# A change to a kernel

A Trainium2 kernel in raw Bass. Each change is traced through the code before it is run; then its result is given, and at the end why.

## The inputs

From the reference program:

~~~python
D_MODEL = 1024
BATCH = 1
SEQ = 512
DEPTH = 2
CHUNK = 64
Q_BLOCK = 128
N_A_LAYERS = DEPTH // 2
N_B_LAYERS = DEPTH - N_A_LAYERS
A_HEADS = 8
A_HEAD_DIM = D_MODEL // (2 * A_HEADS)
B_HEADS = 16
B_HEAD_DIM = D_MODEL // B_HEADS
LEFT_CHUNKS = 8
BAND_CHUNKS = LEFT_CHUNKS + 1
MAX_REL_DIST = 256
D_FF = -(-8 * D_MODEL // (3 * 256)) * 256
ROPE_THETA = 10000.0
LN_EPS = 1e-5
SUBLN_EPS = 1e-5
DEEPNORM_ALPHA = (2 * DEPTH) ** 0.25
DEEPNORM_BETA = (8 * DEPTH) ** -0.25
N_META = 16
EPS = 1e-6
HG_HEADS = 4
HG_DIM = 128
HG_WIDTH = HG_HEADS * HG_DIM
RET_HEADS = 4
RET_DK = 32
RET_DV = 64
RET_QK_WIDTH = RET_HEADS * RET_DK
RET_V_WIDTH = RET_HEADS * RET_DV
ROPE_BASE = 10000.0
LRU_WIDTH = 256
LRU_BLOCKS = 4
LRU_BLOCK = LRU_WIDTH // LRU_BLOCKS
LRU_CONV = 4
LRU_C = 8.0
D_MIX = HG_WIDTH + RET_V_WIDTH + LRU_WIDTH
IN_COLS = sum(IN_SIZES)
IN_SPLITS = tuple(int(s) for s in np.cumsum(IN_SIZES)[:-1])
D_FF_2 = 2816
FFN_CONV = 3
_drawn_inputs = setup_inputs
def setup_inputs(seed=0):
    out = dict(first_inputs(seed))
    for name, value in second_inputs(seed + 1).items():
        if name != "x":
            out[name + "_2"] = value
    return out
def setup_inputs(seed=0):
    import zlib
    import numpy as np
    out = dict(_drawn_inputs(seed))
    spreads = {}
    factors = {'a_subln_g': 4.776,
     'b_rel_bias': 4.545,
     'hg_lb_logits_2': 8.0,
     'hg_norm_g_2': 4.875,
     'ret_norm_g_2': 6.869,
     'lru_gate_a_b_2': 64.0,
     'lru_gate_i_b_2': 33.25,
     'norm_ffn_g_2': 2.955,
     'ffn_conv_b_2': 5.587,
     'final_norm_g_2': 8.014,
     'lru_conv_b_2': 5.985}
    for name, (base, spread) in spreads.items():
        noise = np.random.default_rng([zlib.crc32(name.encode()), seed]).standard_normal(out[name].shape)
        drawn = base * np.exp(spread * noise) if base else spread * noise
        out[name] = __import__('jax').numpy.asarray(drawn.astype(out[name].dtype))
    for name, factor in factors.items():
        out[name] = (out[name] * factor).astype(out[name].dtype)
    return out
~~~

## The kernel

This version passes the check below. Parts that the changes do not touch are left out, as marked.

~~~python
import math
from contextlib import ExitStack
import numpy as np
import concourse.bass as bass
from concourse import mybir
D = 1024
T = 528
META = 16
FF = 2816
NF = FF // 128
ALPHA = 4.0 ** 0.25
RAW = 3
# ... lines 13 to 51 left out
        w = f"m_in{l}"
        widest(w, 1024)
        for h in range(4):
            for c in (1536, 0, 512):
                cols(w, c + 128 * h)
        cols(w, 2816)
        cols(w, 2944)
        wide(w, 2304)
        for c in (2560, 2048, 2176, 3072, 3200, 2688):
            cols(w, c)
        for m in range(8):
            cols(f"m_out{l}", 128 * m)
        ffn(f"g_in{l}", f"g_out{l}")
    return plan
def param_columns():
    at, n = {}, 0
    for name, k in (("ln_g", 32), ("ln_b", 32), ("subln", 1), ("lam", 256), ("nmix", 16), ("nffn", 16),
                    ("nfin", 8), ("lb", 8), ("hgn", 2), ("retn", 2), ("lcw", 16), ("lcb", 4), ("gab", 4),
                    ("gib", 4), ("lru", 4), ("fcw", 264), ("fcb", 88)):
        at[name] = n
        n += k
# ... lines 73 to 81 stand in the diff
            yield from flatten(x)
    elif w is not None:
# ... lines 84 to 98 stand in the diff
def build(nc, wts, xT, mT, pp, cst, cstm, tA, tR, dt_h, biasT, gates, out):
    F = mybir.dt.float32
    R = mybir.dt.float32r
    U8 = mybir.dt.uint8
    ALU = mybir.AluOpType
    ACT = mybir.ActivationFunctionType
    AX = mybir.AxisListType
    plan = unit_plan()
    pc, npp = param_columns()
    pe, act, dve, pool, sp = (Queue(n) for n in ("pe", "act", "dve", "pool", "sp"))
    ctx = ExitStack()
    with ctx:
        def sb(name, shape, dt=F, c=ctx):
            return c.enter_context(nc.sbuf_tensor(name, shape, dt))
        X = sb("X", [128, 8, T])
        XH = sb("XH", [128, 8, T], R)
        XL = sb("XL", [128, 8, T], R)
        raw = sb("raw", [128, RAW, 2048])
        WH = sb("WH", [128, NS, 1024], R)
        WL = sb("WL", [128, NS, 1024], R)
        PP = sb("PP", [128, npp])
        C = sb("C", [128, CN])
        rstd = sb("rstd", [128, T])
        small = sb("small", [128, 64])
        lbvs = [sb(f"lbv{l}", [128, 32]) for l in range(2)]
        P = ctx.enter_context(nc.psum_tensor("P", [128, 4096], F))
        sems = {n: ctx.enter_context(nc.semaphore("s_" + n)) for n in ("pe", "act", "dve", "pool")}
        raw_sem = [ctx.enter_context(nc.semaphore(f"s_raw{i}")) for i in range(RAW)]
        out_sem = ctx.enter_context(nc.semaphore("s_out"))
        nload = [0]
        issue = {"sp": nc.sync.dma_start, "act": nc.scalar.dma_start, "pool": nc.gpsimd.dma_start}
# ... lines 130 to 136 stand in the diff
        ones_mean = C[:, CM:CM + 128]
        ones_head = C[:, CG:CG + 128]
        ones_ret = C[:, CB:CB + 128]
        perm_a = C[:, CPA:CPA + 128]
        perm_r = C[:, CPR:CPR + 128]
        mask_uv = sb("mask_uv", [1, 192], mybir.dt.bfloat16)
        mask_u = mask_uv[:, 0:128]
        mask_v = mask_uv[:, 128:192]
        eps5 = C[:, CE:CE + 1]
        eps6 = C[:, CE + 1:CE + 2]
        def par(name, i, n=1):
            return PP[:, pc[name] + i:pc[name] + i + n]
        ld_x = [load(act, X[:, k, META:T], xT[:, k, :]) for k in range(8)]
        ld_c = load(pool, C[:, :], cst)
        ld_p = load(pool, PP[:, :], pp)
        ld_m = load(pool, X[:, :, 0:META], mT)
        bank_free = [[] for _ in range(8)]
        mask_ready = [pool(do(nc.gpsimd.memset, mask_uv[:, 0:64], 1.0)),
                      pool(do(nc.gpsimd.memset, mask_uv[:, 64:128], 0.0)),
                      pool(do(nc.gpsimd.memset, mask_uv[:, 128:192], NEG))]
# ... lines 157 to 164 left out
        def release(banks, *toks):
            for b in banks:
                bank_free[b] = list(toks)
# ... lines 168 to 174 left out
        def load_chunks(upto):
            while st["load"] <= upto and 2 * st["load"] < len(plan):
# ... lines 177 to 179 left out
                t = sp(do(nc.sync.dma_start, raw[:, s, 0:n], wts[c, :, 0:n]),
                       raw_done.get(c - RAW))
                t.sem, t.val = raw_sem[s], 16 * (c // RAW + 1)
                raw_tok[c] = t
                st["load"] += 1
        def convert(u):
            c, s = u // 2, u % NS
            load_chunks(c)
            a = length(u - 1) if u % 2 else 0
            n = length(u)
            src = raw[:, c % RAW, a:a + n]
            th = act(do(nc.scalar.activation, WH[:, s, 0:n], src, ACT.Copy), raw_tok[c], pe_done.get(u - NS))
            if st["share"] and u % 2:
                tl = pool(do(nc.gpsimd.tensor_tensor, WL[:, s, 0:n], src, WH[:, s, 0:n].bitcast(F), ALU.subtract), th)
            else:
                tl = dve(do(nc.vector.tensor_tensor, WL[:, s, 0:n], src, WH[:, s, 0:n].bitcast(F), ALU.subtract), th)
            conv[u] = [th, tl]
            raw_done.setdefault(c, []).append(tl)
        def need(u):
            while st["conv"] <= u:
                convert(st["conv"])
                st["conv"] += 1
        def run_ahead():
            while st["conv"] < min(len(plan), st["cur"] + NS):
# ... lines 204 to 217 stand in the diff
        def until(condition):
            while not condition():
                step()
        class Lanes:
# ... lines 222 to 228 stand in the diff
                        yield from self.tasks[n].pop(0)
                        self.done[n] += 1
                    else:
                        yield
            def wait(self, pairs):
                until(lambda: min(self.done) >= pairs)
            def finish(self):
# ... lines 236 to 249 stand in the diff
            kt = 0
            total = sum(plan[u][2] for u in units)
            for u in units:
                need(u)
                s = u % NS
                wt = conv[u]
                for k in range(plan[u][2]):
                    for i, (wb, xb) in enumerate(((WL, xh), (WH, xl), (WH, xh))):
                        for a, c0, c1 in segs:
                            first = kt == 0 and i == 0
                            lastm = kt == total - 1 and i == 2
                            t = pe(do(nc.tensor.matmul, P[:, a:a + c1 - c0], wb[:, s, 128 * k:128 * k + 128],
                                            xb[:, kt, c0 - lo_col:c1 - lo_col], start=first, stop=lastm),
                                   w0, wt, xready[kt])
                            w0, wt = None, None
                    kt += 1
                    tick()
                pe_done[u] = t
                st["cur"] = u
                run_ahead()
            return t
        def products(us, xh, xl, xready, regions, lo_col=0):
            need(us[-1])
            toks = [None] * len(us)
            wr = [take(r[2]) + conv[u] for u, r in zip(us, regions)]
            for k in range(8):
                for n, (u, (_, segs, _)) in enumerate(zip(us, regions)):
# ... lines 277 to 283 left out
                tick()
            for u, t in zip(us, toks):
# ... lines 286 to 289 left out
        def widest_product(tiles, banks, xready):
            w0 = take(banks)
            for n in range(4):
# ... lines 293 to 295 left out
                for kk in range(2):
                    k = 2 * n + kk
                    for (c0, c1), b in zip(tiles, banks):
# ... lines 299 to 303 left out
                    for _ in tiles:
                        tick()
# ... lines 306 to 309 left out
        def begin_tiles(us, xh, xl, xready, regions, k1, lo_col=0):
            need(us[-1])
            wr = [take(r[2]) + conv[u] for u, r in zip(us, regions)]
            for k in range(k1):
                for n, (u, r) in enumerate(zip(us, regions)):
                    part_tile(u, xh, xl, xready, r, k, lo_col, wr[n])
                    wr[n] = None
                    tick()
        def part_tile(u, xh, xl, xready, region, k, lo_col, waits):
            for i, (wb, xb) in enumerate(((WL, xh), (WH, xl), (WH, xh))):
                for a, c0, c1 in region[1]:
                    t = pe(do(nc.tensor.matmul, P[:, a:a + c1 - c0], wb[:, u % NS, 128 * k:128 * k + 128],
                              xb[:, k, c0 - lo_col:c1 - lo_col], start=(k == 0 and i == 0), stop=(k == 7 and i == 2)),
                           waits, xready[k])
            return t
        def end_tile(u, xh, xl, xready, region, k1, lo_col=0):
            for k in range(k1, 8):
                t = part_tile(u, xh, xl, xready, region, k, lo_col, None)
                tick()
            pe_done[u] = t
            st["cur"] = u
            run_ahead()
            return t
        def wide_product(u, tiles, region_of, consume, xready):
            need(u + 1)
            for n, (c0, c1) in enumerate(tiles):
                o, banks = region_of(n)
                w0 = take(banks)
                for k in range(8):
                    s, kk = (u + k // 4) % NS, k % 4
                    for i, (xb, wb) in enumerate(((XL, WH), (XH, WL), (XH, WH))):
                        t = pe(do(nc.tensor.matmul, o, xb[:, k, c0:c1], wb[:, s, 256 * kk:256 * kk + 256],
# ... lines 342 to 348 stand in the diff
            run_ahead()
        unit = [0]
        def units(n):
            u = unit[0]
            unit[0] += n
            return list(range(u, u + n))
        def ones_sum(m, src, region, first, last, waits, lo_col=0):
            ap, segs, banks = region
            for a, c0, c1 in segs:
                t = pe(do(nc.tensor.matmul, P[:, a:a + c1 - c0], m, src[:, c0 - lo_col:c1 - lo_col],
                                                             start=first, stop=last), waits)
            return t
        def inv_root(dst, src, eps, waits):
            a = act(do(nc.scalar.activation, dst, src, ACT.Ln, bias=eps), waits)
            return a, act(do(nc.scalar.activation, dst, dst, ACT.Exp, scale=-0.5), a)
        def split(src, h, l, waits, hw):
            th = act(do(nc.scalar.activation, h, src, ACT.Copy), waits, hw)
            tl = dve(do(nc.vector.tensor_tensor, l, src, h.bitcast(F), ALU.subtract), th, waits, hw)
            return th, tl
        tmp = [sb(f"tmp{i}", [128, T]) for i in range(4)]
        tmp_free = [[] for _ in range(4)]
# ... lines 370 to 387 left out
        def residual_ln(l, j, tiles):
# ... lines 389 to 410 left out
            for m in range(8):
# ... lines 412 to 414 left out
                s = act(do(nc.scalar.activation, q[:, C1], X[:, m, C1], ACT.Square), c, fr)
# ... lines 416 to 423 left out
            for m in range(8):
                i, q, fr = temp()
                a = dve(do(nc.vector.tensor_tensor, q[:, C1], X[:, m, C1], rstd[:, C1], ALU.mult), te, cen[m], fr)
                h = feeds and act(do(nc.scalar.activation, XH[:, m, C1], q[:, C1], ACT.Identity,
                                     bias=PP[:, b0 + m:b0 + m + 1], scale=PP[:, g0 + m:g0 + m + 1]), a, x_read)
                f = act(do(nc.scalar.activation, X[:, m, C1], q[:, C1], ACT.Identity, bias=PP[:, b0 + m:b0 + m + 1],
# ... lines 430 to 440 left out
        def phase_fence():
            return [q.last for q in (pe, act, dve)]
# ... lines 443 to 464 left out
        def rope_tile(region, t, dst, dst_free, scale, table, perm, C0, prm_region):
            while len(soon) > 1:
                soon.pop(0)()
# ... lines 468 to 471 left out
            a = act(do(nc.scalar.activation, q[:, 0:n], region[0], ACT.Copy, scale=scale), t, qraw_free[i])
# ... lines 473 to 489 left out
        def decays(l):
# ... lines 491 to 506 left out
            lam = par("lru", 2 * l, 2)
# ... lines 508 to 530 left out
        def transposes(i, src, aT, bank, waits, afree):
            w = take([bank]) + waits
# ... lines 533 to 535 left out
            v = act(do(nc.scalar.activation, aT[:, 0:i + 1, 128 * i:128 * i + 128],
                                           P[:, 512 * bank:512 * bank + 128 * (i + 1)].rearrange("p (j c) -> p j c", c=128),
                                           ACT.Copy), t, afree)
            release([bank], v)
            return t, v
        def attn_a(h, g, lane, qk_ready, v_ready):
            b0 = 2 + 2 * lane
            Q, K, V = QT[g % 2], KT[g % 2], VN
# ... lines 544 to 549 left out
            for i in range(4):
# ... lines 551 to 570 left out
                yield
                yield
# ... lines 573 to 575 left out
                yield
# ... lines 577 to 580 left out
                                               aT[:, j, 128 * j:512], start=(j == 0), stop=(j == 3)), w)
            aT_free[lane] = [t]
            att_last[lane] = t
            att_of.setdefault(g, []).append(t)
            yield
            i1, q, fr = temp()
            s = act(do(nc.scalar.activation, q[:, 0:512], P[:, o:o + 512], ACT.Square), t, fr)
            yield
            t_ms = pe(do(nc.tensor.matmul, P[:, 512 * b0:512 * b0 + 512], ones_head, q[:, 0:512], start=True, stop=True),
                      s, take([b0]))
            yield
            a, b = inv_root(q[:, 0:512], P[:, 512 * b0:512 * b0 + 512], eps5, [t_ms])
            release([b0], a)
            n = dve(do(nc.vector.scalar_tensor_tensor, q[:, 0:512], P[:, o:o + 512], small[:, 3:4], q[:, 0:512],
                                                     ALU.mult, ALU.mult), b, g8)
            release([b0 + 1], n)
            th, tl = split(q[:, 0:512], OH[:, h, :], OL[:, h, :], [n], None)
            tmp_free[i1] = [th, tl]
            o_ready[h] = [th, tl]
        att_last = [None, None]
# ... lines 601 to 607 stand in the diff
                for j in range(2):
                    n = 2 * part + j
                    if early and n < 3:
                        r, t = one(n), early[n]
                    else:
                        r = one(n % 2)
                        t = product(units(1), XH, XL, xr, r)
                    if n == 0 and g >= 2:
                        lanes.wait(g - 1)
                        qk_free[g % 2] = att_of[g - 2]
                    ready.append(rope_tile(r, t, dst[g % 2][:, j, :], qk_free[g % 2], 0.125 if part == 0 else 1.0,
                                           cosA, perm_a, (META, T), one(6)))
            while soon:
                soon.pop(0)()
            if g % 2 == 0:
                t = widest_product(nat, (0, 1, 6, 7), xr)
                lanes.wait(g)
                vt = []
                for n, bk in enumerate((0, 1, 6, 7)):
                    v = act(do(nc.scalar.activation, VN[:, n, :], P[:, 512 * bk:512 * bk + 512], ACT.Copy), t, att_last)
                    release([bk], v)
                    vt.append(v)
            for n in range(2):
# ... lines 631 to 637 stand in the diff
        residual_ln(0, 0, lambda m, r: end_tile(us[m], OH, OL, o_ready, r, 6, META) if m < 3 else
                    product(units(1), OH, OL, o_ready, r, lo_col=META))
        ph.close()
        def swiglu(l):
            ph = ExitStack()
            fence = phase_fence()
            HH = sb(f"HH{l}", [128, NF, 512], R, ph)
            HL = sb(f"HL{l}", [128, NF, 512], R, ph)
            hr = []
            early = products(units(3), XH, XL, xr, [one(0), one(1), one(2)])
            def tile(n):
                if n == 5 + 2 * l:
                    decays(l)
                r = one(n % 4)
                return r, early[n] if n < 3 else product(units(1), XH, XL, xr, r)
            for m in range(NF):
                rg, tg = tile(2 * m)
                i, q, fr = temp()
                a = act(do(nc.scalar.activation, q[:, 0:512], rg[0], ACT.Silu), tg, fr)
                release(rg[2], a)
                ru, tu = tile(2 * m + 1)
# ... lines 659 to 685 left out
        def attn_b(tile, g, lane, qk_ready, v_ready):
            b0 = 2 + 2 * lane
            Q, K, V = QB[g % 2], KB_[g % 2], VB
# ... lines 689 to 694 left out
            for half in range(2):
# ... lines 696 to 700 left out
                for i in range(4):
# ... lines 702 to 715 left out
                    yield
                    yield
                    t, v = transposes(i, p, aT, b0, [c], aT_free[lane])
                    pr_free[lane] = [t]
                    ev.append(v)
                    yield
                bt_free[slot] = [c]
                o = 512 * (b0 + 1)
                w = take([b0 + 1]) + ev + v_ready
                for j in range(4):
                    t = pe(do(nc.tensor.matmul, P[s0:s0 + 64, o + 128 * j:o + 512],
                                                          V[:, j, vc + s0:vc + s0 + 64],
                                                          aT[:, j, 128 * j:512], start=(j == 0), stop=(j == 3)), w)
                aT_free[lane] = [t]
                yield
                oe.append(t)
            att_last[lane] = t
            att_of.setdefault(g, []).append(t)
            ob = oB[lane]
            a = act(do(nc.scalar.activation, ob[:, :], P[:, o:o + 512], ACT.Copy), oe, ob_free[lane])
            release([b0 + 1], a)
            th, tl = split(ob[:, :], OH2[:, tile, :], OL2[:, tile, :], [a], fence)
            ob_free[lane] = [th, tl]
            o_ready[tile] = [th, tl]
# ... lines 740 to 746 stand in the diff
                for j in range(2):
                    n = 2 * part + j
                    if early and n < 3:
                        r, t = one(n), early[n]
                    else:
                        r = one(n % 2)
                        t = product(units(1), XH, XL, xr, r)
                    if n == 0 and g >= 2:
                        lanes.wait(g - 1)
                        qk_free[g % 2] = att_of[g - 2]
                    a = act(do(nc.scalar.activation, dst[g % 2][:, j, :], r[0], ACT.Copy, scale=0.125 if part == 0 else 1.0), t, qk_free[g % 2])
                    release(r[2], a)
                    ready.append(a)
            if g % 2 == 0:
                t = widest_product(nat, (0, 1, 6, 7), xr)
                lanes.wait(g)
                vt = []
                for n, bk in enumerate((0, 1, 6, 7)):
                    v = act(do(nc.scalar.activation, VB[:, n, :], P[:, 512 * bk:512 * bk + 512], ACT.Copy), t, fence, att_last)
                    release([bk], v)
                    vt.append(v)
            for n in range(2):
# ... lines 769 to 775 stand in the diff
        residual_ln(1, 0, lambda m, r: end_tile(us[m], OH2, OL2, o_ready, r, 6, META) if m < 3 else
                    product(units(1), OH2, OL2, o_ready, r, lo_col=META))
        ph.close()
        swiglu(1)
        squares = {}
        def add_square(m):
            i, q, fr = temp()
            squares[m] = (i, q, act(do(nc.scalar.activation, q[:, :], X[:, m, :], ACT.Square), x_done[m], fr))
        def sum_square(m):
            i, q, s = squares.pop(m)
            ms = two(3)
            t = ones_sum(ones_mean, q, ms, m == 0, m == 7, [s, ld_c] + (take(ms[2]) if m == 0 else []))
            tmp_free[i] = [t]
            squares["all"] = t
        def rms(g0, final=False):
            ms = two(3)
            if not final:
                need(st["cur"] + NS)
            a, b = inv_root(rstd[:, :], ms[0], eps6, [squares.pop("all"), rstd_free])
            release(ms[2], a)
            for m in range(8):
# ... lines 797 to 799 left out
                if final:
                    tok = load(sp, out[:, m, :], q[:, C1], n)
# ... lines 802 to 822 left out
        def mixer(l):
# ... lines 824 to 834 left out
            Qs = (Q0, rstd)
            G2 = sb(f"hG2{l}", [128, T], F, ph)
            tab = sb(f"tab{l}", [128, 2, T], F, ph)
            dec = [sb(f"dec{l}{i}", [128, T], F, ph) for i in range(2)]
            gw = sb(f"gw{l}", [128, 4, 128], F, ph)
            LX = sb(f"LX{l}", [128, 2, T + 3], F, ph)
            ld_mask = load(pool, maskw[:, :], cstm, fence)
            ld_tab = load(pool, tab[:, :, :], tR, fence)
            ld_gw = load(pool, gw[:, :, :], gates[l, :, :, :], fence)
            first = {}
            def fr(name):
                if name in first:
                    return first[name]
                return fence
            lb_ready, sp_ready = layer_const[l]
            lbv = lbvs[l]
            sc_zero = pool(do(nc.gpsimd.memset, SC[:, :], 0.0), fence)
            sm_zero = pool(do(nc.gpsimd.memset, SM[:, :], 0.0), fence)
            lx_zero = pool(do(nc.gpsimd.memset, LX[:, :, 0:3], 0.0), fence)
            first["SC"] = [sc_zero]
# ... lines 855 to 861 stand in the diff
            vi_ready, vr_ready = [], []
            def nat5_region(n):
                b = 2 * (n % 2) + (n // 2) % 2
                return P[0:(16 if n == 0 else 128), 512 * b:512 * b + 256], [b]
            def keep(dst, c0, lst):
                def f(n, o, t):
                    k = 16 if n == 0 else 128
                    v = act(do(nc.scalar.activation, dst[0:k, n, c0:c0 + 256], o, ACT.Copy), t, fence)
                    lst.append(v)
                    return [v]
                return f
            def out_split(src, k, waits, ti):
                th, tl = split(src, GH[:, k, :], GL[:, k, :], waits, fence)
                if ti is not None:
                    tmp_free[ti] = [th, tl]
                g_ready[k] = [th, tl]
                return [th, tl]
            g_ready = [None] * 8
            def segments(c0, c1):
                return [(a, b) for a, b in ((c0, min(c1, 264)), (max(c0, 264), c1)) if a < b]
# ... lines 882 to 886 left out
            def hgrn(h, toks):
                zA, zK, zQ, zG = toks
                Q = Qs[h % 2]
                Gb = (G, G2)[h % 2]
                now = {"A": zA, "B": pool(do(nc.gpsimd.memset, B[:, :], 1.0), fr("B"))}
                scd = SC[:, 0:2560].rearrange("p (j c) -> p j c", c=640)[:, :, 0:128]
                done = []
                def prep(lev):
                    if lev < 0:
                        return Q, K, [zQ, zK]
# ... lines 897 to 899 left out
                    if lev < 2:
                        d1 = dve(do(nc.vector.tensor_tensor, qa[:, :], Q[:, :], A[:, :], ALU.mult), now["A"], zQ, qb_free[b])
                    else:
                        d1 = dve(do(nc.vector.tensor_tensor, QAv[:, :, 1, :], Qv[:, :, 1, :], Av[:, :, 1, :], ALU.mult),
                                 now["A"], zQ, qb_free[b])
                    if lev == 0:
                        kb, d2 = K, zK
                    elif lev < 3:
                        d2 = dve(do(nc.vector.tensor_tensor, kb[:, :], K[:, :], B[:, :], ALU.mult), now["B"], zK, qb_free[b])
                    else:
                        d2 = dve(do(nc.vector.tensor_tensor, KBv[:, :, 0, :], Kv[:, :, 0, :], Bv[:, :, 0, :], ALU.mult),
                                 now["B"], zK, qb_free[b])
# ... lines 912 to 921 left out
                for lev in range(-1, 7):
# ... lines 923 to 944 left out
                    yield
                dense = []
                for lev, blocks in ((7, ((0, 128, 256), (2, 384, 512))), (8, ((0, 256, 512), (1, 256, 512)))):
# ... lines 948 to 965 left out
                    for js, c0, c1, oo in evs:
                        v = act(do(nc.scalar.activation, SC[:, 512 * js + c0:512 * js + c1], P[:, oo:oo + c1 - c0], ACT.Copy),
# ... lines 968 to 970 left out
                    yield
                t = pe(do(nc.tensor.matmul, P[0:16, 512 * 5:512 * 6], KBs[1][:, 0:16], QAs[1][:, META:T], start=True, stop=True),
                       d1, d2, take([5]))
                v = act(do(nc.scalar.activation, SM[:, META:T], P[0:16, 512 * 5:512 * 6], ACT.Copy), t, fr("SM"))
                release([5], v)
                dense.append(v)
                qb_free[1] = [t]
                acc = done
                yield
                first["A"] = first["B"] = first["K"] = first[f"Q{h % 2}"] = [d1, d2, t]
                reg = two(3)
                w = take(reg[2]) + dense + acc + vi_ready
                o = 1024 * 3 + 248
                for a, b in segments(0, T):
                    t = pe(do(nc.tensor.matmul, P[:, o + a:o + b], VI[0:16, 0, 128 * h:128 * h + 128], SM[:, a:b],
                                                        start=True, stop=False, skip_group_check=True), w)
                for j in range(4):
                    s0 = META + 128 * j
                    for a, b in segments(s0, T):
                        t = pe(do(nc.tensor.matmul, P[:, o + a:o + b], VI[:, 1 + j, 128 * h:128 * h + 128], SC[:, 512 * j + a - META:512 * j + b - META],
                            start=False, stop=True, skip_group_check=True), w)
                first["SC"] = first["SM"] = [t]
                hg_scored.append(h)
                yield
                i, q, f_ = temp()
                s = act(do(nc.scalar.activation, q[:, :], reg[0], ACT.Square), t, f_)
                yield
                r2 = two(2)
                t2 = ones_sum(ones_head, q, r2, True, True, [s] + take(r2[2]))
                yield
                a_, b_ = inv_root(q[:, :], r2[0], eps6, [t2])
                release(r2[2], a_)
                n1 = dve(do(nc.vector.scalar_tensor_tensor, q[:, :], reg[0], par("hgn", l), q[:, :], ALU.mult, ALU.mult), b_)
                release(reg[2], n1)
                n2 = dve(do(nc.vector.tensor_tensor, q[:, :], q[:, :], Gb[:, :], ALU.mult), n1, zG)
                out_split(q[:, :], h, [n2], i)
                first[f"G{h % 2}"] = [n2]
                hg_done.append(h)
            def last_of(name):
                return first.get(name, fence)
            t = widest_product([nat5[1], nat5[2], nat5[3], nat5[4], nat5[0]], (0, 1, 2, 3, 4), xr)
            for n, bk in ((1, 0), (2, 1), (3, 2), (4, 3), (0, 4)):
                k = 128 if n else META
                v = act(do(nc.scalar.activation, VI[0:k, n, :], P[0:k, 512 * bk:512 * bk + 512], ACT.Copy), t, fence)
                release([bk], v)
                vi_ready.append(v)
            for h in range(4):
                def tile():
                    r = region()
                    return r, product(units(1), XH, XL, xr, r)
                if h >= 2:
                    until(lambda: h - 2 in hg_done)
                r, t = tile()
                Gb = (G, G2)[h % 2]
                zG = act(do(nc.scalar.activation, Gb[:, :], r[0], ACT.Silu), t, last_of(f"G{h % 2}"))
                release(r[2], zG)
                r, t = tile()
                zQ = act(do(nc.scalar.activation, Qs[h % 2][:, :], r[0], ACT.Silu), t, last_of(f"Q{h % 2}"), rstd_free)
                release(r[2], zQ)
                r, t = tile()
                until(lambda: h == 0 or h - 1 in hg_scored)
                i, q, f_ = temp()
                j, q2, f2 = temp()
                s1 = act(do(nc.scalar.activation, q[:, :], r[0], ACT.Sigmoid), t, f_)
                s2 = act(do(nc.scalar.activation, q2[:, :], r[0], ACT.Sigmoid, scale=-1.0), t, f2)
                release(r[2], s2)
                zA = dve(do(nc.vector.tensor_scalar, A[:, :], q[:, :], lbv[:, 4 + h:5 + h], lbv[:, h:h + 1],
                            ALU.mult, ALU.add), s1, lb_ready, last_of("A"))
# ... lines 1039 to 1045 stand in the diff
                t = product(units(1), XH, XL, xr, r)
                v = act(do(nc.scalar.activation, LX[:, n, 3:T + 3], r[0], ACT.Copy), t, fence)
                release(r[2], v)
                lx_t.append(v)
            u = units(2)
            wide_product(u[0], nat5, nat5_region, keep(VR, 0, vr_ready), xr)
            def ret_gate(n):
                r = region()
                t = product(units(1), XH, XL, xr, r)
                v = act(do(nc.scalar.activation, (G, G2)[n][:, :], r[0], ACT.Silu), t, first[f"G{n}"])
                release(r[2], v)
                gr.append(v)
            until(lambda: 2 in hg_done)
            ret_gate(0)
            until(lambda: 3 in hg_scored)
            LY = (QA, KB)
            LR = [K, Q0, rstd]
            def lru():
                lrf = [first["K"], first["Q0"], first["Q1"]]
                for n in range(2):
                    Y = LR[0]
                    x = LX[:, n, :]
                    def cw(j, n=n):
                        return PP[:, pc["lcw"] + 8 * l + 2 * j + n:pc["lcw"] + 8 * l + 2 * j + n + 1]
                    c = dve(do(nc.vector.tensor_scalar, Y[:, :], x[:, 3:T + 3], cw(3), par("lcb", 2 * l + n), ALU.mult, ALU.add),
                            lx_t[n], lx_zero, lrf[0])
                    for j in range(3):
                        c = dve(do(nc.vector.scalar_tensor_tensor, Y[:, :], x[:, j:j + T], cw(j), Y[:, :], ALU.mult, ALU.add), c)
                    yield
                    rg_ = two(2)
                    t = ones_sum(gw[:, n, :], Y, rg_, True, True, [c, ld_gw] + take(rg_[2]))
                    s1 = act(do(nc.scalar.activation, LR[1][:, :], rg_[0], ACT.Sigmoid, bias=par("gab", 2 * l + n)), t, lrf[1])
                    release(rg_[2], s1)
                    ri = two(2)
                    t = ones_sum(gw[:, 2 + n, :], Y, ri, True, True, [c, ld_gw] + take(ri[2]))
                    s2 = act(do(nc.scalar.activation, LR[2][:, :], ri[0], ACT.Sigmoid, bias=par("gib", 2 * l + n)), t, lrf[2])
                    release(ri[2], s2)
                    yield
                    i, q, f1 = temp()
                    th = act(do(nc.scalar.activation, q[:, :], LR[1][:, :], ACT.Tanh, scale=lbv[:, 24 + n:25 + n]), s1, f1, sp_ready)
                    ea = act(do(nc.scalar.activation, LR[1][:, :], LR[1][:, :], ACT.Exp, scale=lbv[:, 26 + n:27 + n]), th, sp_ready)
                    ix = dve(do(nc.vector.tensor_tensor, Y[:, :], Y[:, :], LR[2][:, :], ALU.mult), s2, t)
                    a2 = dve(do(nc.vector.tensor_tensor, LR[2][:, :], LR[1][:, :], LR[1][:, :], ALU.mult), ea, ix)
                    a3 = dve(do(nc.vector.scalar_tensor_tensor, q[:, :], LR[2][:, :], 1.0, q[:, :], ALU.add, ALU.mult), a2, th)
                    a4 = act(do(nc.scalar.activation, q[:, :], q[:, :], ACT.Sqrt), a3)
                    a5 = dve(do(nc.vector.tensor_tensor, Y[:, :], Y[:, :], q[:, :], ALU.mult), a4, ix)
                    a6 = dve(do(nc.vector.tensor_tensor_scan, q[:, :], LR[1][:, :], Y[:, :], 0.0, ALU.mult, ALU.add), a5, ea)
                    a7 = dve(do(nc.vector.tensor_tensor, q[:, :], q[:, :], LY[n][:, :], ALU.mult), a6, ly_t[n])
                    o = out_split(q[:, :], 6 + n, [a7], i)
                    lrf = [[a5, a6], [a6], [a3]]
                    lr_end[:] = [a5, a6, a7]
                    yield
# ... lines 1098 to 1101 left out
            for n, (dst, name) in enumerate(((QR, "A"), (KR, "B"))):
# ... lines 1103 to 1105 left out
                a = act(do(nc.scalar.activation, qx[:, :], r[0], ACT.Copy), t, qb_free)
# ... lines 1107 to 1119 left out
            def retention():
                while len(dec_free) < 2 or 3 not in hg_done:
                    yield
                dfree = list(dec_free)
                for n in range(2):
# ... lines 1125 to 1127 left out
                    for half in range(2):
# ... lines 1129 to 1150 left out
                        yield
# ... lines 1152 to 1161 left out
                        yield
                    i, q, f1 = temp()
                    a = act(do(nc.scalar.activation, q[:, :], reg[0], ACT.Copy), t, f1)
                    release(reg[2], a)
                    yield
                    r2 = two(2)
                    t = ones_sum(ones_ret, q, r2, True, True, [a] + take(r2[2]))
                    c = dve(do(nc.vector.tensor_tensor, q[:, :], q[:, :], r2[0], ALU.subtract), t)
                    release(r2[2], c)
                    yield
                    k, q2, f2 = temp()
                    s = act(do(nc.scalar.activation, q2[:, :], q[:, :], ACT.Square), c, f2)
                    yield
                    t = ones_sum(ones_ret, q2, r2, True, True, [s] + take(r2[2]))
                    x1, x2 = inv_root(q2[:, :], r2[0], eps6, [t])
                    release(r2[2], x1)
                    c = dve(do(nc.vector.scalar_tensor_tensor, q[:, :], q[:, :], par("retn", l), q2[:, :],
                                                                         ALU.mult, ALU.mult), x2, c)
                    tmp_free[k] = [c]
                    Gb = (G, G2)[n]
                    while len(gr) <= n:
                        yield
# ... lines 1184 to 1202 stand in the diff
            residual(lambda m, r: end_tile(us[m], GH, GL, g_ready, r, 4) if m < 2 else
                     product(units(1), GH, GL, g_ready, r), 3)
            st["share"] = False
            ph.close()
        def conv_glu(l):
            ph = ExitStack()
            fence = phase_fence()
            HH = sb(f"GHH{l}", [128, NF, T], R, ph)
            HL = sb(f"GHL{l}", [128, NF, T], R, ph)
            hr = []
            def conv_tile(r, t, c):
                def w(j):
                    k = pc["fcw"] + 132 * l + 44 * j + c
                    return PP[:, k:k + 1]
                i, y, f_ = temp()
                p = r[0]
                a = act(do(nc.scalar.activation, y[:, :], p, ACT.Identity, bias=par("fcb", 44 * l + c), scale=w(2)), t, f_)
                b = dve(do(nc.vector.scalar_tensor_tensor, y[:, 1:T], p[:, 0:T - 1], w(1), y[:, 1:T], ALU.mult, ALU.add), a)
                b = dve(do(nc.vector.scalar_tensor_tensor, y[:, 2:T], p[:, 0:T - 2], w(0), y[:, 2:T], ALU.mult, ALU.add), b)
                release(r[2], b)
# ... lines 1223 to 1251 left out
        sp(None, outs)
        assert unit[0] == len(plan)
        for q in (pe, act, dve, pool):
            n = 0
            for _, _, t in q.items:
                if t.sem is None and t.used:
                    n += 1
                    t.sem, t.val = sems[q.name], n
        def emit(q, e):
            seen = {}
            mine = sems.get(q.name)
            for what, waits, t in q.items:
                need_ = {}
                for w in waits:
                    k = w.sem.num if hasattr(w.sem, "num") else id(w.sem)
                    if seen.get(k, 0) < w.val:
                        if k not in need_ or need_[k][1] < w.val:
                            need_[k] = (w.sem, w.val)
                for k, (s, v) in need_.items():
                    e.wait_ge(s, v)
                    seen[k] = v
                if what is None:
                    continue
                ins = what[0](*what[1], **what[2])
                if t.sem is not None:
                    ins.then_inc(t.sem, 1 if t.sem is mine else 16)
        block = ctx.enter_context(nc.Block())
        @block.sync
        def _(e):
            emit(sp, e)
        @block.gpsimd
        def _(e):
            emit(pool, e)
        @block.scalar
        def _(e):
            emit(act, e)
        @block.vector
        def _(e):
            emit(dve, e)
        @block.tensor
        def _(e):
            emit(pe, e)
def constants():
    f = np.float32
    c = np.zeros((128, CN), f)
    eye = np.eye(128, dtype=f)
# ... lines 1298 to 1313 left out
    inv = (f(10000.0) ** (-np.arange(0, 64, 2, dtype=f) / f(64))).astype(f)
    ang = np.arange(512, dtype=f)[:, None] * inv[None, :]
    co, si = np.cos(ang).T, np.sin(ang).T
    ta = np.stack([np.concatenate([co] * 4), np.concatenate([-si, si, -si, si])], 1).astype(f)
    th = (f(10000.0) ** (-np.linspace(0.0, 1.0, 16, dtype=f))).astype(f)
    ang = np.arange(T, dtype=f)[:, None] * th[None, :]
    co, si = np.cos(ang).T, np.sin(ang).T
    tr = np.stack([np.concatenate([co] * 8), np.concatenate([-si, si] * 4)], 1).astype(f)
    h = np.arange(4, dtype=np.float64)
# ... lines 1323 to 1336 left out
def pack_params(p):
    at, n = param_columns()
    out = np.zeros((128, n), np.float32)
    def put(name, a):
        out[:, at[name]:at[name] + a.shape[1]] = a
# ... lines 1342 to 1357 left out
    put("lru", tiles(p["lru_lambda_2"]))
# ... lines 1359 to 1361 left out
def kernel(**inputs):
    import concourse.bacc as _bacc
    from concourse.bass_utils import run_bass_kernel_spmd as _run
    p = {k: np.asarray(v) for k, v in inputs.items()}
# ... lines 1366 to 1388 left out
    args = [nc.dram_tensor("in_" + k, a.shape, mybir.dt.from_np(a.dtype), kind="ExternalInput").ap()
            for k, a in arrays.items()]
    args.append(nc.dram_tensor("out_0", (128, 8, 512), mybir.dt.float32, kind="ExternalOutput").ap())
    build(nc, *args)
    r = _run(nc, [{"in_" + k: a for k, a in arrays.items()}], core_ids=[0])
    o = r.results[0]["out_0"]
    return np.ascontiguousarray(o.transpose(1, 0, 2).reshape(1024, 512).T)[None]
~~~

## The check

Each version is built for the chip and then run in the instruction-level simulator with its race detector on. The run must end, and the outputs must be finite and agree with the reference within bounds. A version can fail by a data race, a semaphore race, a deadlock, NaN or inf, wrong values, a read of memory that it has not written, or a refusal by the build. The simulator fills memory that was never written with NaN and refuses most reads of bytes that still belong to an earlier tile.

## Change 1, to the kernel above

~~~diff
--- before.py
+++ after.py
@@ -73,9 +73,10 @@
     return at, n
 CI, CM, CG, CB, CPA, CPR, CE = 0, 128, 256, 384, 512, 640, 768
 CN = 772
+SLACK = 0.0
 class Tok:
     def __init__(self, eng):
-        self.eng, self.used, self.sem, self.val = eng, False, None, 0
+        self.eng, self.used, self.sem, self.val, self.time = eng, False, None, 0, 0.0
 def flatten(w):
     if isinstance(w, (list, tuple)):
         for x in w:
@@ -84,15 +85,43 @@
         yield w
 def do(method, *args, **named):
     return method, args, named
+def columns(ap):
+    n = 1
+    for x in ap.shape[1:]:
+        n *= x
+    return n
+def length_us(name, what):
+    method, args, _ = what
+    if name == "pe":
+        last = args[-1]
+        return (0.21 if last.dtype == mybir.dt.float32r else 0.85) * columns(args[0]) / 512 + 0.01
+    if name == "sp" or len(args) < 2:
+        return 3.0
+    if name == "act":
+        return 0.2 + columns(args[0]) / 1400
+    if name == "dve":
+        return 0.08 + max(columns(args[0]), columns(args[1]) if isinstance(args[1], bass.AP) else 0) / 960
+    return 1.0
 class Queue:
     def __init__(self, name):
         self.name, self.items = name, []
         self.last = None
+        self.clock, self.func = 0.0, None
+    def advance(self, what, waits):
+        t = max([self.clock] + [w.time + 0.1 for w in waits]) + length_us(self.name, what)
+        f = what[1][2] if self.name == "act" and len(what[1]) > 2 else None
+        if f is not None and f not in (mybir.ActivationFunctionType.Copy, mybir.ActivationFunctionType.Square,
+                                       mybir.ActivationFunctionType.Identity):
+            t += 0 if f == self.func else 1.3
+            self.func = f
+        self.clock = t
+        return t
     def __call__(self, what, *waits):
         flat = list(flatten(waits))
         for w in flat:
             w.used = True
         t = Tok(self.name)
+        t.time = self.advance(what, flat) if what else self.clock
         self.items.append((what, flat, t))
         self.last = t
         return t
@@ -130,7 +159,9 @@
         def load(queue, dst, src, *waits):
             s = ctx.enter_context(nc.semaphore(f"s_ld{nload[0]}"))
             nload[0] += 1
+            c = queue.clock
             t = queue(do(issue[queue.name], dst, src), *waits)
+            t.time, queue.clock = t.time + 1.0, c + 0.1
             t.used, t.sem, t.val = False, s, 16
             return t
         ident = C[:, CI:CI + 128]
@@ -204,14 +235,24 @@
                 convert(st["conv"])
                 st["conv"] += 1
         background = []
-        def step():
-            if background:
-                g = background.pop(0)
-                try:
-                    next(g)
-                    background.append(g)
-                except StopIteration:
-                    pass
+        def step(entry=None):
+            if not background:
+                return
+            e = entry or min(background, key=lambda x: x[1])
+            counts = [len(q.items) for q in (act, dve, pool, pe)]
+            try:
+                next(e[0])
+            except StopIteration:
+                background.remove(e)
+                return
+            grown = [len(q.items) - c for q, c in zip((act, dve, pool, pe), counts)]
+            times = [q.clock for q, g in zip((act, dve, pool), grown) if g]
+            if times:
+                e[1] = max(times)
+            elif not grown[3]:
+                e[1] = max(e[1], pe.clock) + 0.05
+        def behind(gen):
+            background.append([gen, 0.0])
         def drain():
             while background:
                 step()
@@ -222,7 +263,7 @@
             def __init__(self):
                 self.tasks, self.done, self.closed = [[], []], [0, 0], False
                 for n in range(2):
-                    background.append(self.run(n))
+                    behind(self.run(n))
             def run(self, n):
                 while self.tasks[n] or not self.closed:
                     if self.tasks[n]:
@@ -236,14 +277,12 @@
                 self.closed = True
                 drain()
         soon = []
-        pace = {"rate": 0.6, "due": 0.0}
-        def tick(w=1.0):
+        def tick():
             while soon:
                 soon.pop(0)()
-            pace["due"] = min(pace["due"] + w * pace["rate"], 3.0)
-            while pace["due"] >= 1.0:
-                pace["due"] -= 1.0
-                step()
+            for e in list(background):
+                if e[1] <= pe.clock + SLACK:
+                    step(e)
         def product(units, xh, xl, xready, region, lo_col=0):
             ap, segs, banks = region
             w0 = take(banks)
@@ -342,7 +381,7 @@
                                         start=(k == 0 and i == 0), stop=(k == 7 and i == 2)),
                                w0, conv[u], conv[u + 1], xready[k])
                         w0 = None
-                    tick(0.5)
+                    tick()
                 release(banks, *consume(n, o, t))
             pe_done[u] = pe_done[u + 1] = t
             st["cur"] = u + 1
@@ -601,7 +640,6 @@
         att_of = {}
         lanes = Lanes()
         for g in range(4):
-            pace["rate"] = (0.5, 0.65, 0.65, 1.0)[g]
             ready = []
             early = products(units(3), XH, XL, xr, [one(0), one(1), one(2)]) if g == 0 else []
             for part, dst in ((0, QT), (1, KT)):
@@ -631,7 +669,6 @@
                 lanes.tasks[n].append(attn_a(2 * g + n, g, n, ready, vt))
         x_read[:] = [pe_done[unit[0] - 1]]
         us = units(3)
-        pace["rate"] = 1.7
         lanes.wait(3)
         begin_tiles(us, OH, OL, o_ready, [ln_region(m) for m in range(3)], 6, META)
         lanes.finish()
@@ -740,7 +777,6 @@
         att_of = {}
         lanes = Lanes()
         for g in range(4):
-            pace["rate"] = (0.5, 1.1, 1.1, 1.6)[g]
             ready = []
             early = products(units(3), XH, XL, xr, [one(0), one(1), one(2)]) if g == 0 else []
             for part, dst in ((0, QB), (1, KB_)):
@@ -769,7 +805,6 @@
                 lanes.tasks[n].append(attn_b(2 * g + n, g, n, ready, vt))
         x_read[:] = [pe_done[unit[0] - 1]]
         us = units(3)
-        pace["rate"] = 2.5
         lanes.wait(3)
         begin_tiles(us, OH2, OL2, o_ready, [ln_region(m) for m in range(3)], 6, META)
         lanes.finish()
@@ -855,7 +890,6 @@
             first["SM"] = [sm_zero]
             rot = [0]
             st["share"] = True
-            pace["rate"] = 0.7
             def region():
                 rot[0] += 1
                 return two(rot[0] % 2)
@@ -1039,7 +1073,7 @@
                 zK = dve(do(nc.vector.tensor_scalar, K[:, :], q2[:, :], lbv[:, 4 + h:5 + h], float(128 ** -0.5),
                             ALU.mult, ALU.mult), s2, lb_ready, last_of("K"))
                 tmp_free[i], tmp_free[j] = [zA], [zK]
-                background.append(hgrn(h, (zA, zK, zQ, zG)))
+                behind(hgrn(h, (zA, zK, zQ, zG)))
             lx_t, ly_t, gr = [], [], []
             for n in range(2):
                 r = region()
@@ -1184,19 +1218,18 @@
                     c = dve(do(nc.vector.tensor_tensor, q[:, :], q[:, :], Gb[:, :], ALU.mult), c, gr[n])
                     out_split(q[:, :], 4 + n, [c], i)
                     yield
-            background.append(retention())
+            behind(retention())
             for n in range(2):
                 r = region()
                 t = product(units(1), XH, XL, xr, r)
                 v = act(do(nc.scalar.activation, LY[n][:, :], r[0], ACT.Gelu_apprx_tanh), t, qb_free)
                 release(r[2], v)
                 ly_t.append(v)
-            background.append(lru())
+            behind(lru())
             until(lambda: 3 in hg_done)
             ret_gate(1)
             x_read[:] = [pe_done[unit[0] - 1]]
             us = units(2)
-            pace["rate"] = 1.5
             begin_tiles(us, GH, GL, g_ready, [two(0), two(1)], 4)
             drain()
             rstd_free[:] = lr_end
~~~

### Trace

1. Hunks in order.
 - `SLACK` is added and `Tok` gains `time`.
 - `columns`, `length_us` and `Queue.advance` are added. They read shapes and dtypes and write `clock`, `func` and `time`.
 - `load` adjusts `t.time` and `queue.clock`.
 - `step` takes an entry `[gen, time]`, and `behind` appends one.
 - `Lanes` registers its two runners through `behind`.
 - `tick` loses its rate and steps each entry whose time is due.
 - `wide_product` calls `tick()`.
 - Every `pace["rate"]` line goes.
 - `hgrn`, `retention` and `lru` are registered through `behind`.
 - No buffer, bank, shape or chip instruction is altered. The order in which generators add their instructions to the queues can change.

2. Does the cost model itself crash?
 - A PE item reads `last = args[-1]`. For `matmul(P.., wb.., xb..)` with named start/stop that is the moving operand, which has a dtype.
 - A matmul with 512 float32r columns gives 0.21 + 0.01; fp32 gives 0.86.
 - The pool memset has two positional arguments and falls through to 1.0. Pool loads do the same, and the sp load returns 3.0.
 - An ACT load has two arguments: `columns(args[0])` is 512, and `len(what[1]) > 2` is false, so `f` is None.
 - A DVE `tensor_scalar` has an AP as `args[1]`, and `isinstance` guards a float there.
 - `sp(None, outs)` takes `if what else self.clock`.
 - `t.time` starts at 0.0 in `Tok`, so every wait token has the field. The printed calls are all served.

3. Can the times leak into semaphores?
 - `emit` uses only `t.sem` and `t.val`. `load` still sets `t.used, t.sem, t.val = False, s, 16` after the queue call, and each load has its own semaphore.
 - The engine counters are assigned after all items are recorded, by walking `q.items`. A reordered queue is renumbered consistently.
 - Every wait refers to a token already made, so the recorded order is a topological order over all queues. A new interleaving cannot close a cycle of waits.
 - The raw slots use `t.val = 16 * (c // RAW + 1)`. They are driven by `convert`, which only the foreground reaches, and its unit order is unchanged.

4. List handling in `tick`: `for e in list(background): if e[1] <= pe.clock + SLACK: step(e)`.
 - With two lanes at 0.0, the first tick steps both.
 - If one ends, `background.remove(e)` takes it from the real list while the copy goes on. No other entry is removed meanwhile, because `step(e)` advances only e.
 - `entry or min(...)` is sound because a two-element list is truthy.
 - The old `step` popped the generator before `next`; the new one leaves it listed. A generator that itself called `step` could pick itself and raise "already executing". The printed bodies of `attn_a`, `attn_b`, `hgrn`, `lru`, `retention` and `Lanes.run` call no `until`, `tick` or `need`. The bodies of `take` and `temp` are left out.

5. Can `until` or `drain` spin for ever while building?
 - An idle lane adds nothing, so its time becomes `max(e[1], pe.clock) + 0.05`. Say the idle lane is at 100.00 and the busy one at 103.0: after about 60 idle steps the busy one is the minimum.
 - A PE-only step leaves `e[1]` as it was, but the generator has progressed.
 - `retention` spins on `3 not in hg_done`, and `hgrn(3)` becomes the minimum in the same way. It later spins on `len(gr) <= n`; `ret_gate(1)` precedes `drain()`, so `gr` has two entries by then.
 - For the middle `until(lambda: 3 in hg_done)`, the foreground needs only `hgrn(3)`, which needs no foreground product. All of these end.

6. Can a lane lose its ordering with the projections?
 - g=0 and g=1 write separate buffers through `g % 2`.
 - At g=2, `if n == 0 and g >= 2: lanes.wait(g - 1)` requires one task in each lane, then `qk_free[0] = att_of[0]` covers both heads.
 - At g=3 the wait is for two tasks. For the new V at g=2, `lanes.wait(g)` makes both lanes finish g=0 and g=1, and `att_last` holds the last readers.
 - The lanes use banks 2,3 and 4,5 by `b0 = 2 + 2 * lane`; the foreground has 0, 1, 6 and 7, and at g=0, before the lanes have tasks, its early tiles use bank 2 too. Neither lane's pace affects the other's banks.
 - `lanes.wait(3)` precedes `begin_tiles(..., 6, META)`, so `o_ready[0..5]` exist. `lanes.finish()` drains before `end_tile` reads 6 and 7. These were counted conditions before and still are.

7. The mixer is more delicate: can `hgrn(h)` overtake the tail of `hgrn(h-1)` and take `two(3)` while it is held?
 - The tail takes `two(3)` and releases it at n1, three resumptions later.
 - `hgrn(h)` is registered only after `h - 1 in hg_scored`, and needs eight level yields, two dense ones and one more before its own `take(reg[2])`.
 - Each printed level issues DVE work, so h is set to at least the DVE clock. The tail's time came from earlier ACT work, or stays put on its PE-only step `t2`. `tick` gives both due entries one step per pass, older first.
 - ACT could lead DVE, making the tail later than h. PE waits for evacuations through `w.time`, and h's own ACT work moves h to the same ACT clock. Eleven steps against three is therefore not reached.

8. SC, SM, K, A and B between heads: `first["A"] = ... = [d1, d2, t]` and `first["SC"] = first["SM"] = [t]` are set before `hg_scored.append(h)`. The `until` on `hg_scored` precedes the next zA and zK. Reuse of Q and G is held back by `h - 2 in hg_done`. No rate takes part.

9. `two(2)` is held by the hgrn tail from t2 to a_, across one yield. Could `lru` take it meanwhile?
 - `hgrn(3)` has three resumptions left after `until(lambda: 3 in hg_scored)`. Then come two QR/KR products and two LY products, each with eight ticks, before `behind(lru())`.
 - A tick is about 3 x 528 columns, roughly 0.68 in model time, so about 20 pass. The tail costs Square about 0.6, then Ln and Exp at about 1.9 each. It ends well before lru.
 - `lru` and `retention` both use `two(2)`, but each of their printed takes is released before a yield, so any interleaving of them is ordered. What the hgrn levels take while h-1 holds `two(2)` is in left-out lines. Alternation there existed before and stays similar.

10. Temporaries: could four rotating `tmp` buffers wrap onto one that is held?
 - `hgrn`'s tail holds one. The foreground takes two per head, next separated by `h - 2 in hg_done`.
 - `retention` holds two at most, and `lru` one within a single step, once for each of its two halves. Slow retention and fast lru gives two further calls at most, which is within four.
 - The attention tail holds one per lane over three short yields. `temp` itself is left out.

11. Removing the `pace` assignments leaves no printed reader of `pace`, and both printed `background.append` calls for the mixer were converted.

12. Weighing: no certain fault was found. Dependencies are tokens and counted conditions, and the clock only picks a legal interleaving. The riskiest access is `lru`'s `take(rg_[2])` on banks 4 and 5 against `hgrn(3)`'s tail; the four intervening products after `until(lambda: 3 in hg_scored)` close it by timing, and `release(r2[2], a_)` supplies the token. What doubt remains is a bank or temporary held across a yield in unseen lines, which would show as a data race. The forecast is a pass.

Verdict before the run: it passes the check (chance of passing: 79 in 100).

### Result

The version failed with a data race.

~~~text
PsumBankConflict: PSUM bank conflict (core 0): Activation READ(P) and the earlier PE WRITE(P) both use PSUM bank 4, partitions 0-31, and nothing orders them: the earlier instruction is PE instruction #6273 and engine Activation is only synchronized with PE instructions through #6269.
Prior Instruction I-14619 :  PE Matmult out=[dt.float32@P_set+2432:[[4096, 128], [1, 128]]] in=[dt.float32@hQA0_set+400:[[528, 128], [1, 128]], dt.float32@hK0_set+400:[[528, 128], [1, 128]]] start_tensor_calc=False stop_tensor_calc=True tile_size=(128, 128) tile_position=(0, 0) 
Current Instruction I-2280 : ACT Activation wait:S[s_pe]>=540 out=[dt.float32@tmp2_set:[[528, 128], [1, 528]]] in=[dt.float32@P_set+2296:[[4096, 128], [1, 528]], dt.float32@C_set+769:[[772, 128], [1, 1]], 1, 0] func=ActivationFunctionType.Ln  update:S[s_act]++1
~~~

## Trying a fix

The Activation read is `hgrn`'s tail: `Ln` with eps6 (C column 769) over `two(2)`, 528 columns from P+2296, in banks 4 and 5. The PE write at P+2432 pairs `hQA0` with `hK0`, which fits level 0 of the next head, where `kb` is `K`. Columns 400 on are its fourth block, so likely #6270 to #6273 are that level and #6269 ends `t2`. The tail yields between `t2` and `inv_root` while it holds the banks, and nothing orders the level's write against the read. The pass `if e[1] <= pe.clock + SLACK: step(e)` in `tick`, or the minimum picked by `step`, now admits that resumption. A repair can record sum and evacuation in one resumption. Removing that `yield` does so and leaves the clock-driven overlap; waiting for `hg_done` would remove more.

~~~diff
--- before.py
+++ after.py
@@ -1032,5 +1032,4 @@
                 r2 = two(2)
                 t2 = ones_sum(ones_head, q, r2, True, True, [s] + take(r2[2]))
-                yield
                 a_, b_ = inv_root(q[:, :], r2[0], eps6, [t2])
                 release(r2[2], a_)
~~~

The take of banks 4 and 5, the sum, the `Ln` and the release now stand in one resumption, so a later level takes the banks with the release's token. No buffer or count grows. The printed `retention` and `lru` takes of `two(2)` already have this form. What remains is a level that holds bank 4 or 5 across its own yield in left-out lines, or a temporary or `two(3)` overtaken later, which this first message could hide. Chance of passing: 77 in 100.

The patched version passed the check.

The run confirms that recording `t2`, its evacuation and the release in one resumption cures the fault; the patched version was not run on a chip. It gives up one switching point in the tail, and the clock stays. That the write is level 0 of the next head remains a guess at left-out lines. `reg`, which is `two(3)`, is still held across two yields before `release(reg[2], n1)`, kept apart by resumption counts, not by a token.

## Why change 1 failed

In the printed code only `release` updates `bank_free`, so a bank held across a `yield` is not protected by tokens. The old rate likely protected it: 24 ticks at 0.7 give 16 steps, and the tail ends at resumption 15. The Trainium skill's page "PSUM — Partial Sum Buffer" makes a TensorE write and a ScalarE read in one bank and quadrant at the same time a collision; the sums could also be overwritten before being read.

The trace in hindsight. Step 9 went wrong. It asked who could take `two(2)` across the yield, tested `lru` by model time, and dismissed the next head's levels with "Alternation there existed before and stays similar". That was assumed. The resumption count under the old rate suggests that the tail had finished before the next head was registered, so there was likely no such alternation.

Step 7 worked out that h and the tail of h-1 run side by side, yet applied this only to `two(3)`. The printed `yield` between `take(r2[2])` and `release(r2[2], a_)` was the warning.

Step 12's claim that the clock "only picks a legal interleaving" is false for a bank held across a yield. It also named the wrong rival, `lru`.

Two counts are wrong without effect on the verdict. Step 10 gives the attention tail three yields, but the printed `attn_a` holds its temporary across two. Step 11 speaks of "both" printed `background.append` calls for the mixer, but the diff converts three: `hgrn`, `retention` and `lru`.

To carry over. When a change alters how generators interleave, list every `take` whose `release` comes after a `yield`, and count under old and new pacing whether another generator can take the same bank in between.
